# A change to a kernel

A Trainium2 kernel in Tile for eight cores. Each change is traced through the code before it is run; then its result is given, and at the end why.

## The inputs

From the reference program:

~~~python
D_MODEL = 1024
BATCH = 1
SEQ = 512
DEPTH = 2
CHUNK = 64
N_META = 16
Q_BLOCK = 128
PAD = Q_BLOCK - N_META
N_A_LAYERS = DEPTH // 2
N_B_LAYERS = DEPTH - N_A_LAYERS
RMS_EPS = 1e-6
GN_EPS = 1e-5
ROPE_THETA = 10000.0
MASK_VALUE = -1e30
RET_HEADS = 4
RET_QK_DIM = D_MODEL // RET_HEADS
RET_V_DIM = 2 * D_MODEL // RET_HEADS
RET_IN = 2 * RET_HEADS * RET_QK_DIM + 2 * RET_HEADS * RET_V_DIM
MLA_HEADS = 8
MLA_NOPE = 128
MLA_ROPE = 64
MLA_V = 128
MLA_Q_RANK = 768
MLA_KV_RANK = 512
FFN_HIDDEN = ((8 * D_MODEL + 3 * 256 - 1) // (3 * 256)) * 256
kernel_name = "yoco_retention_mla_meta_chunk_causal_trunk"
_drawn_inputs = setup_float32
def setup_float32(seed: int = 0) -> dict:
    key = jax.random.key(0)
    ks = jax.random.split(key, 24)
    f32 = jnp.float32
    res = (2 * DEPTH) ** -0.5
    def w(k, shape, fan_in, scale=1.0):
        return jax.random.normal(k, shape, f32) * (fan_in ** -0.5) * scale
    def gain(k, shape):
        return 1.0 + 0.02 * jax.random.normal(k, shape, f32)
    return {
        "x": jax.random.normal(ks[0], (BATCH, SEQ, D_MODEL), f32),
        "meta": jax.random.normal(ks[1], (N_META, D_MODEL), f32),
        "norm_mix_g": gain(ks[2], (DEPTH, D_MODEL)),
        "norm_ffn_g": gain(ks[3], (DEPTH, D_MODEL)),
        "ret_w_in": w(ks[4], (N_A_LAYERS, D_MODEL, RET_IN), D_MODEL),
        "ret_gn_g": gain(ks[5], (N_A_LAYERS, RET_HEADS * RET_V_DIM)),
        "ret_w_o": w(ks[6], (N_A_LAYERS, RET_HEADS * RET_V_DIM, D_MODEL), RET_HEADS * RET_V_DIM, res),
        "mla_norm_kv_g": gain(ks[7], (D_MODEL,)),
        "mla_w_kv_a": w(ks[8], (D_MODEL, MLA_KV_RANK + MLA_ROPE), D_MODEL),
        "mla_kv_a_norm_g": gain(ks[9], (MLA_KV_RANK,)),
        "mla_w_kv_b": w(ks[10], (MLA_KV_RANK, MLA_HEADS * (MLA_NOPE + MLA_V)), MLA_KV_RANK),
        "mla_w_q_a": w(ks[11], (N_B_LAYERS, D_MODEL, MLA_Q_RANK), D_MODEL),
        "mla_q_a_norm_g": gain(ks[12], (N_B_LAYERS, MLA_Q_RANK)),
        "mla_w_q_b": w(ks[13], (N_B_LAYERS, MLA_Q_RANK, MLA_HEADS * (MLA_NOPE + MLA_ROPE)), MLA_Q_RANK),
        "mla_w_o": w(ks[14], (N_B_LAYERS, MLA_HEADS * MLA_V, D_MODEL), MLA_HEADS * MLA_V, res),
        "ffn_w1": w(ks[15], (DEPTH, D_MODEL, FFN_HIDDEN), D_MODEL),
        "ffn_w3": w(ks[16], (DEPTH, D_MODEL, FFN_HIDDEN), D_MODEL),
        "ffn_w2": w(ks[17], (DEPTH, FFN_HIDDEN, D_MODEL), FFN_HIDDEN, res),
        "final_g": gain(ks[18], (D_MODEL,)),
    }
def setup_float32(seed=0):
    import zlib
    import numpy as np
    out = dict(_drawn_inputs(seed))
    spreads = {}
    factors = {'norm_mix_g': 4.311,
     'norm_ffn_g': 5.255,
     'ret_gn_g': 8.0,
     'mla_norm_kv_g': 8.0,
     'mla_kv_a_norm_g': 8.0,
     'mla_q_a_norm_g': 8.0,
     'final_g': 2.907}
    for name, (base, spread) in spreads.items():
        noise = np.random.default_rng([zlib.crc32(name.encode()), seed]).standard_normal(out[name].shape)
        drawn = base * np.exp(spread * noise) if base else spread * noise
        out[name] = __import__('jax').numpy.asarray(drawn.astype(out[name].dtype))
    for name, factor in factors.items():
        out[name] = (out[name] * factor).astype(out[name].dtype)
    return out
def setup_inputs():
    return {k: jnp.asarray(v).astype(jnp.bfloat16) for k, v in setup_float32(0).items()}
~~~

## The kernel

This version passes the check below. Parts that the changes do not touch are left out, as marked.

~~~python
import math
from contextlib import ExitStack
import numpy as np
import concourse.bass as bass
from concourse import mybir
from concourse.kernels.custom_comms import mesh
G8 = [list(range(8))]
ALL = ("core_a", "core_b", "hbm")
F32 = mybir.dt.float32
F16 = mybir.dt.float16
BF = mybir.dt.bfloat16
I32 = mybir.dt.int32
AF = mybir.ActivationFunctionType
ALU = mybir.AluOpType
AX = mybir.AxisListType
SYNC = mybir.DependencyInfo(mybir.DependencyClass.Sync, mybir.DependencyReason.DATA)
def input_shard_spec():
    return {
        "ffn_w1": (None, None, ALL),
        "ffn_w3": (None, None, ALL),
        "ffn_w2": (None, ALL, None),
        "mla_w_kv_b": (None, ALL),
        "mla_w_q_b": (None, None, ALL),
        "mla_w_o": (None, ALL, None),
        "ret_gn_g": (None, ALL),
        "ret_w_o": (None, ALL, None),
    }
def _tables():
    def rope(dim):
        inv = (1.0 / (np.float32(10000.0) ** (np.arange(0, dim, 2, dtype=np.float32) / np.float32(dim)))).astype(np.float32)
        ang = np.arange(528, dtype=np.float32)[:, None] * inv[None, :]
        return np.cos(ang).astype(np.float32).T, np.sin(ang).astype(np.float32).T
# ... lines 33 to 53 left out
def kernel(tc, ins, outs):
# ... lines 55 to 60 left out
    with ExitStack() as stack:
# ... lines 62 to 65 left out
        ET = mybir.EngineType
        stack.enter_context(tc.manual_schedule(engines={ET.PE, ET.DVE, ET.Activation, ET.Pool, ET.SP}))
        def T(shape, dt, name):
            return sb.tile(shape, dt, name=name)
        def W(shape, dt, tag, bufs=1):
            return wk.tile(shape, dt, name=tag, tag=tag, bufs=bufs)
        def mm_ps():
            return pm.tile([128, 512], F32, tag="mm", name="mm")
        def tp_ps(dt=F16):
            return pt.tile([128, 1024], dt, tag="tp", name="tp")
        load = {"a": 0}
        def pick(cols):
            load["a"] = 1 - load["a"]
            return "a" if load["a"] else "d"
        def evict(out_, in_, cols=256):
            if pick(cols) == "a":
                nc.scalar.copy(out_, in_)
            else:
                nc.vector.tensor_copy(out=out_, in_=in_)
        def evict_scaled(out_, in_, scale, cols=256):
            if pick(cols) == "a":
                nc.scalar.activation(out_, in_, AF.Copy, scale=scale)
            else:
                nc.vector.tensor_scalar(out=out_, in0=in_, scalar1=scale, scalar2=None, op0=ALU.mult)
        pe_ns = [0.0]
        last_mm = [None]
        def matmul(out_, lhsT, rhs, start, stop):
            cols = 1
            for s in out_.shape[1:]:
                cols *= s
            pe_ns[0] += max(25.0, cols / 1.95)
            last_mm[0] = nc.tensor.matmul(out_, lhsT=lhsT, rhs=rhs, start=start, stop=stop)
        def transpose(out_, in_, ident):
            cols = out_.shape[-1]
            pe_ns[0] += max(30.0, cols / 1.95)
            last_mm[0] = nc.tensor.transpose(out_, in_, ident)
        wz = T([128, 512], BF, "wz")
        nc.vector.memset(wz[:], 0.0)
        def warm(n, cols=512):
            ps = mm_ps()
            for _ in range(n):
                nc.tensor.matmul(ps[:, 0:cols], lhsT=wz[:, 0:128], rhs=wz[:, 0:cols], start=True, stop=True)
        pending = []
        dma_at = [0.0]
        ffw = []
        done = set()
        def pump(now):
            if not pending and len(ffw) == 1 and {"ffn00", "ffn01"} <= done:
                ffw.append(load_ffn(1))
            while pending and now >= dma_at[0] and (pending[0][3] is None or pending[0][3] in done):
                o_, i_, ns, _ = pending.pop(0)
                d = nc.sync.dma_start(out=o_, in_=i_)
                if last_mm[0] is not None:
                    tc.add_manual_dep(d.ins, last_mm[0].ins.name, SYNC, reason="load pacing")
                dma_at[0] = max(dma_at[0], now) + (0.9 if now < 15000 else 2.5) * ns
        class Wait:
            def __init__(self, lat=0.0, hi=False, cond=None, stage=False):
                self.lat, self.hi, self.cond, self.stage = lat, hi, cond, stage
        GO = Wait()
        def drive(gens):
            st = [{"g": g, "ready": 0.0, "hi": False, "cond": None, "stage": 0, "i": i} for i, g in enumerate(gens)]
            now = 0.0
            while st:
                ok = [s for s in st if s["cond"] is None or s["cond"]()]
                rd = [s for s in ok if s["ready"] <= now]
                if not rd:
                    gap = min(s["ready"] for s in ok) - now
                    if gap > 300 and len(st) == 2:
                        warm(int(gap * 0.5 / 262) + 1)
                    now += gap
                    pump(now)
                    continue
                s = min(rd, key=lambda s: (not s["hi"], s["stage"], s["i"]))
                pe_ns[0] = 0.0
                try:
                    w = next(s["g"])
                except StopIteration:
                    st.remove(s)
                    continue
                now += pe_ns[0]
                s["ready"] = now + w.lat
                s["hi"], s["cond"] = w.hi, w.cond
                s["stage"] += w.stage
                pump(now)
        NO = [34, 32]
        ya = [T([128, 8, 1024], BF, "ya%d" % h) for h in range(2)]
        flat = [t[:].rearrange("p a c -> p (a c)") for t in ya]
        gat = [T([128, 8, 10 * n], F16, "gat%d" % n) for n in NO]
        xb = [T([128, 128 * n], F16, "xb%d" % n) for n in NO]
        hg = [[xb[h][:, 32 * n * c : 32 * n * c + 32 * n] for c in range(2)] for h, n in enumerate(NO)]
        a2a = [[xb[h][:, 32 * n * c : 32 * n * c + 32 * n] for c in range(2, 4)] for h, n in enumerate(NO)]
        rg = [T([128, 8, 3 * n], F32, "rg%d" % n) for n in NO]
        st_all = [T([128, 8, 6], F32, "sta0"), T([128, 8, 4], F32, "sta1")]
# ... lines 159 to 161 left out
        def exchange(out_ap, in_ap, **kw):
            s = cc.sems[slot[0]]
            slot[0] += 1
            inc = cc.remote_dma_broadcast_einops(out_ap, in_ap, remote_sem=s, **kw)
            cc.wait_inc(s, inc, acquire=[out_ap])
        dma = nc.sync.dma_start
        x = ins["x"][0]
        xt = [W([128, 1024], BF, "src%d%d" % (i // 2, i % 2)) for i in range(4)]
        xm = T([16, 1024], BF, "xm")
        idh = T([128, 128], F16, "idh")
        GR = {}
        g_all = T([62, 128], BF, "g_all")
        row = 0
        gsrc = []
        for nm, ap, n in [
            ("mix", ins["norm_mix_g"].rearrange("l (a b) -> (l a) b", b=128), 16),
            ("gn", ins["ret_gn_g"][0].rearrange("(a b) -> a b", b=128), 2),
            ("ffn", ins["norm_ffn_g"].rearrange("l (a b) -> (l a) b", b=128), 16),
            ("kv", ins["mla_norm_kv_g"].rearrange("(a b) -> a b", b=128), 8),
            ("kva", ins["mla_kv_a_norm_g"].rearrange("(a b) -> a b", b=128), 4),
            ("qa", ins["mla_q_a_norm_g"][0].rearrange("(a b) -> a b", b=128), 6),
            ("fin", ins["final_g"].rearrange("(a b) -> a b", b=128), 8),
        ]:
            GR[nm] = (row, n)
            gsrc.append((g_all[row : row + n, :], ap))
            row += n
        ng = row
        for nm in ("mix", "ffn"):
            a0 = GR[nm][0]
            GR[nm + "0"], GR[nm + "1"] = (a0, 8), (a0 + 8, 8)
        g_mix0 = T([8, 128], BF, "g_mix0")
        nc.gpsimd.dma_start(out=g_mix0[:], in_=ins["norm_mix_g"][0].rearrange("(a b) -> a b", b=128))
        nc.scalar.dma_start(out=idh[:], in_=t_id[:, :])
        dma(out=xt[0][:], in_=x[0:128, :])
        nc.scalar.dma_start(out=xm[:], in_=ins["meta"][:, :])
        dma(out=xt[1][:], in_=x[128:256, :])
        pid = nc.sync.partition_id()
        hd = pid // 2
        w_in = ins["ret_w_in"][0]
        def W_load(name, ap, kt, cols, step=8):
            step = min(step, kt)
            t = T([128, kt, cols], BF, name)
            v = ap.rearrange("(k p) c -> p k c", p=128)
            for k in range(0, kt, step):
                dma(out=t[:, k : k + step, :], in_=v[:, k : k + step, :])
            return t
        wqk = W_load("wqk", w_in[:, bass.ds((pid % 2) * 1024 + hd * 256, 256)], 8, 256, 4)
        rcs = T([128, 2, 528], F16, "rcs")
        dma(out=rcs[:], in_=t_ret[:, :, :])
        wv = W_load("wv", w_in[:, bass.ds(pid * 256 + 2048, 256)], 8, 256)
        dma(out=xt[2][:], in_=x[256:384, :])
        dma(out=xt[3][:], in_=x[384:512, :])
        dec = T([128, 512], F32, "dec")
        dma(out=dec[:], in_=t_dec[bass.ds(pid, 1), :, :].rearrange("o p c -> (o p) c"))
        decm = T([16, 528], F32, "decm")
        dma(out=decm[:], in_=t_decm[bass.ds(pid, 1), :, :].rearrange("o p c -> (o p) c"))
        for o_, i_ in gsrc:
            nc.gpsimd.dma_start(out=o_, in_=i_)
        wg = W_load("wg", w_in[:, bass.ds(pid * 256 + 4096, 256)], 8, 256)
        wro = W_load("wro", ins["ret_w_o"][0], 2, 1024)
        xo = T([66, 1024], BF, "xo")
        dma(out=xo[0:32, :], in_=x[bass.ds(pid * 32, 32), :])
        dma(out=xo[32:34, :], in_=ins["meta"][bass.ds(pid * 2, 2), :])
        dma(out=xo[34:66, :], in_=x[bass.ds(pid * 32 + 256, 32), :])
        own_cs = T([128, 66], F32, "own_cs")
        dma(out=own_cs[:], in_=t_own[bass.ds(pid, 1), :, :].rearrange("o p c -> (o p) c"))
        def later(out_, in_, nbytes, need=None):
            pending.append((out_, in_, nbytes / 330.0, need))
        def later_w(name, ap, kt, cols, alloc=None, step=2, pool=sb, at=None):
            if at is None:
                t = pool.tile([128, kt, alloc or cols], BF, name=name)
            else:
                t = flat[at[0]][:, at[1] : at[1] + kt * (alloc or cols)].rearrange("p (k c) -> p k c", k=kt)
            v = ap.rearrange("(k p) c -> p k c", p=128)
            for k in range(0, kt, step):
                later(t[:, k : k + step, 0:cols], v[:, k : k + step, :], 256.0 * step * cols)
            return t
        def load_ffn(l):
            a = later_w("w1", ins["ffn_w1"][l], 8, 352, step=2, pool=wk)
            b = later_w("w3", ins["ffn_w3"][l], 8, 352, step=2, pool=wk)
            c = W([128, 3, 1024], BF, "w2")
            for k in range(2):
                later(c[:, k, :], ins["ffn_w2"][l, 128 * k : 128 * k + 128, :], 262144.0)
            later(c[0:96, 2, :], ins["ffn_w2"][l, 256:352, :], 196608.0)
            return a, b, c
# ... lines 247 to 255 left out
        idb = T([128, 128], BF, "idb")
# ... lines 257 to 276 left out
        gT = T([128, 64], F32, "gT")
        gT0 = T([128, 8], F32, "gT0")
        def g_of(nm):
            a, n = GR[nm]
            return gT[:, a : a + n]
        def newton_rsqrt(v, n, tag, p=128):
            y, a = W([p, n], F32, "nry" + tag), W([p, n], F32, "nra" + tag)
            nc.vector.tensor_scalar(out=y[:].bitcast(I32), in0=v.bitcast(I32), scalar1=-0.5, scalar2=float(0x5F1FFFF9), op0=ALU.mult, op1=ALU.add)
            for c0, c1 in ((0.703952253, 2.38924456), (0.5, 3.0)):
                nc.vector.scalar_tensor_tensor(out=a[:], in0=y[:], scalar=-c0, in1=y[:], op0=ALU.mult, op1=ALU.mult)
                nc.vector.tensor_tensor(out=a[:], in0=a[:], in1=v, op=ALU.mult)
                nc.vector.scalar_tensor_tensor(out=y[:], in0=a[:], scalar=c0 * c1, in1=y[:], op0=ALU.add, op1=ALU.mult)
            return y
        def bc_mid(ap2, k):
            return ap2.unsqueeze(1).to_broadcast([128, k, ap2.shape[1]])
        def bc_last(ap2, n):
            return ap2.unsqueeze(2).to_broadcast([128, ap2.shape[1], n])
        NT = [272, 256]
        coff = [0, 272]
        A2A_NS, A2A_GAP, STAT_NS = 1900.0, 900.0, 2000.0
        def tok_tiles(half):
            return [(0, 128), (1, 128), (4, 16)] if half == 0 else [(2, 128), (3, 128)]
        def tcol(i):
            return 256 if i == 4 else 128 * (i % 2)
        hT = [T([128, 8, 34], F32, "hT0"), T([128, 8, 32], F32, "hT1")]
        hnT = [T([128, 8, n], F16, "hnT%d" % n) for n in NT]
        qT = [T([128, 2, 272], F16, "qT0"), T([128, 2, 256], F16, "qT1")]
        kT = [T([128, 2, 272], F16, "kT0"), T([128, 2, 256], F16, "kT1")]
        Vt = T([128, 5, 256], F16, "Vt")
        sg = T([128, 5, 256], F16, "sg")
        KT = T([128, 528], F16, "KT")
        KR = T([64, 528], F16, "KR")
        VV = T([128, 5, 128], F16, "VV")
        vpid = nc.vector.partition_id()
        vpb = (vpid // 2) * 2
        def mean_rstd(half, sqs, tag="", vr=None):
# ... lines 313 to 332 left out
        def pre_gain(dst, h, g):
            nc.vector.tensor_tensor(out=dst, in0=h, in1=bc_last(g, h.shape[2]), op=ALU.mult)
        def view8(t, w):
            if len(t.shape) == 3:
                t = t[:].rearrange("p r c -> p (r c)")
            return t[:, 0 : 8 * w].rearrange("p (r c) -> p r c", r=8)
# ... lines 339 to 355 left out
        def apply(dst, t, rstd):
            nc.vector.tensor_tensor(out=dst, in0=t[:], in1=bc_mid(rstd, t.shape[1]), op=ALU.mult)
        def out_proj(half, n, nk, lhs, rhs):
            N = 8 * n
            per = 512 // N
            parts = []
            for c in range(2):
                src = W([128, 8, 4, n], F16, "src%d%d" % (half, c))
                for i, d in enumerate(range(4 * c, 4 * c + 4, per)):
                    ps = mm_ps()
                    for e in range(per):
                        for k in range(nk):
                            matmul(ps[:, e * N : e * N + N], lhs(k, d + e), rhs(k), k == 0, k == nk - 1)
                    pv = ps[:, 0 : per * N].rearrange("p (d s t) -> p s d t", s=8, t=n)
                    o_ = src[:, :, d - 4 * c : d - 4 * c + per, :]
                    if i % 2 == 0:
                        nc.scalar.copy(o_, pv)
                    else:
                        nc.vector.tensor_copy(out=o_, in_=pv)
                    if d + per < 4 * c + 4:
                        yield GO
                dst = view8(a2a[half][c], 4 * n)
                exchange(dst, src[:].rearrange("p s d t -> p s (d t)"), rearrange="R p S c -> S p R c")
                parts.append(dst)
                if c == 0:
                    yield GO
            yield Wait(A2A_NS, hi=True, stage=True)
            return parts
        def norm_gather(half, n, gname, red):
            g = g_of(gname)
            X = []
            def consume(c, h, cs):
                hn = W([128, 4, n], F16, "hn%d%d" % (half, c))
                pre_gain(hn[:], h, g[:, cs])
                def send():
                    dst = view8(hg[half][c], 4 * n)
                    exchange(dst, hn[:].rearrange("p d t -> p (d t)"), repeat="R p f -> S p R f")
                    X.append(dst.rearrange("p r (d t) -> p r d t", t=n))
                return send
            sq = yield from absorb(half, n, red, consume)
            rstd = mean_rstd(half, [(sq, 1024.0)])
            yield Wait(2000, hi=True)
            rd = view8(rg[half], n)
            exchange(rd, rstd[:], repeat="R p f -> S p R f")
            yield Wait(300, stage=True)
            return (lambda k: X[k // 4][:, :, k % 4, :]), rd
        xst = [None, None]
        def prep(half):
            n = NT[half]
            tiles = tok_tiles(half)
            if half == 0:
                tp = tp_ps(BF)
                transpose(tp[:, 0:8], g_mix0[:], idb[0:8, 0:8])
                nc.vector.tensor_copy(out=gT0[:], in_=tp[:, 0:8])
                x_squares(0)
            for d in range(8):
                warm(1, 256)
                if d == 4 and half == 0:
                    x_rstd(0)
                tp = tp_ps(BF)
                for ti, (i, p) in enumerate(tiles):
                    src = xm if i == 4 else xt[i]
                    transpose(tp[:, tcol(i) : tcol(i) + p], src[:, 128 * d : 128 * d + 128], idb[0:p, 0:p])
                evict_scaled(hnT[half][:, d, :], tp[:, 0:n], gT0[:, d : d + 1], n)
                yield GO
            done.add("prep%d" % half)
        def x_squares(half):
            for ti, (i, p) in enumerate(tok_tiles(half)):
                src = xm[:] if i == 4 else xt[i][:]
                s = ss[half][0:p, ti : ti + 1]
                if ti % 2 == 0:
                    nc.scalar.activation(junk_a[0:p, :], src, AF.Square, accum_out=s)
                else:
                    nc.vector.scalar_tensor_tensor(out=junk_d[0:p, :], in0=src, scalar=1.0, in1=src, op0=ALU.mult, op1=ALU.mult, accum_out=s)
        def x_rstd(half):
            tiles = tok_tiles(half)
            nt = len(tiles)
            s = ss[half]
            nc.vector.tensor_scalar(out=s[:], in0=s[:], scalar1=1.0 / 1024, scalar2=1e-6, op0=ALU.mult, op1=ALU.add)
            rs = newton_rsqrt(s[:], nt, "x%d" % half)
            dgs = T([128, nt, 128], F16, "dgx%d" % half)
            for ti, (i, p) in enumerate(tiles):
                nc.vector.tensor_scalar(out=dgs[0:p, ti, 0:p], in0=idh[0:p, 0:p], scalar1=rs[0:p, ti : ti + 1], scalar2=None, op0=ALU.mult)
            xst[half] = rs, dgs
        def tables(half, dgs):
            n = NT[half]
            ps = mm_ps()
            for ti, (i, p) in enumerate(tok_tiles(half)):
                matmul(ps[:, tcol(i) : tcol(i) + p], ones_b[0:p, :], dgs[0:p, ti, 0:p], True, True)
            tab = T([128, 2, n], F16, "tab%d" % half)
            nc.vector.tensor_tensor(out=tab[:], in0=rcs[:, :, coff[half] : coff[half] + n], in1=bc_mid(ps[:, 0:n], 2), op=ALU.mult)
            return tab
        def retention(half):
            n = NT[half]
            tiles = tok_tiles(half)
            if half:
                yield Wait(cond=lambda: "v0" in done)
            yield from prep(half)
            rs, dgs = xst[half]
            raw = W([128, 2, n], F16, "raw%d" % half, 2)
            tab = tables(half, dgs) if half else None
            for m in range(2):
                ps = mm_ps()
                for k in range(8):
                    matmul(ps[:, 0:n], wqk[:, k, 128 * m : 128 * m + 128], hnT[half][:, k, :], k == 0, k == 7)
                nc.scalar.copy(raw[:, m, :], ps[:, 0:n])
                if m == 0 and half == 0:
                    x_squares(1)
                yield GO
            tab = tab or tables(half, dgs)
            cos, sin = tab[:, 0, :], tab[:, 1, :]
            t = W([128, 4, n], F16, "rt%d" % half)
            own = W([128, 2, n], F16, "raw%d" % half, 2)
            nc.vector.tensor_tensor(out=t[:, 0, :], in0=raw[:, 0, :], in1=cos, op=ALU.mult)
            nc.vector.tensor_tensor(out=t[:, 1, :], in0=raw[:, 1, :], in1=sin, op=ALU.mult)
            nc.vector.tensor_tensor(out=t[:, 2, :], in0=raw[:, 0, :], in1=sin, op=ALU.mult)
            nc.vector.tensor_tensor(out=t[:, 3, :], in0=raw[:, 1, :], in1=cos, op=ALU.mult)
            nc.vector.tensor_tensor(out=own[:, 0, :], in0=t[:, 0, :], in1=t[:, 1, :], op=ALU.subtract)
            nc.vector.tensor_tensor(out=own[:, 1, :], in0=t[:, 2, :], in1=t[:, 3, :], op=ALU.add)
            qk = view8(xb[half], 2 * n)
            exchange(qk, own[:].rearrange("p a t -> p (a t)"), repeat="R p f -> S p R f")
            done.add("x%d" % half)
            o_sb = W([128, 3, 256], F32, "ft%d" % half)
            if half == 0:
                x_rstd(1)
            else:
                yield Wait(cond=lambda: "core0" in done)
            for ti, (i, p) in enumerate(tiles):
                ps = mm_ps()
                for k in range(8):
                    matmul(ps[0:p, 0:256], hnT[half][:, k, tcol(i) : tcol(i) + p], wv[:, k, :], k == 0, k == 7)
                nc.scalar.activation(Vt[0:p, i, :], ps[0:p, 0:256], AF.Copy, scale=rs[0:p, ti : ti + 1])
                yield GO
            done.add("v%d" % half)
            def gate(ti):
                i, p = tiles[ti]
                ps = mm_ps()
                for k in range(8):
                    matmul(ps[0:p, 0:256], hnT[half][:, k, tcol(i) : tcol(i) + p], wg[:, k, :], k == 0, k == 7)
                nc.scalar.activation(sg[0:p, i, :], ps[0:p, 0:256], AF.Silu, scale=rs[0:p, ti : ti + 1])
            if half:
                gate(0)
                yield GO
                gate(1)
                yield GO
            else:
                yield Wait(cond=lambda: "x1" in done)
                tp = tp_ps(BF)
                transpose(tp[:, 0:ng], g_all[0:ng, :], idb[0:ng, 0:ng])
                nc.vector.tensor_copy(out=gT[:, 0:ng], in_=tp[:, 0:ng])
                tpx = tp_ps(BF)
                for d in range(8):
                    transpose(tpx[:, 66 * d : 66 * d + 66], xo[:, 128 * d : 128 * d + 128], idb[0:66, 0:66])
                tv = tpx[:, 0:528].rearrange("p (d t) -> p d t", t=66)
                nc.scalar.copy(hT[0][:], tv[:, :, 0:34])
                nc.scalar.copy(hT[1][:], tv[:, :, 34:66])
            for i_, d_ in ((0, qT[half]), (1, kT[half])):
                nc.vector.tensor_copy(out=d_[:].rearrange("p a t -> p (a t)"), in_=qk[:, bass.ds(vpb + i_, 1), :].rearrange("p a c -> p (a c)"))
            done.add("qk%d" % half)
            q0 = 256 * half
            scs = {}
            ps = mm_ps()
            for k in range(2):
                matmul(ps[0:16, 0:n], kT[0][:, k, 256:272], qT[half][:, k, :], k == 0, k == 1)
            scm = T([16, n], F16, "scm%d" % half)
            nc.vector.tensor_tensor(out=scm[:], in0=ps[0:16, 0:n], in1=decm[:, coff[half] : coff[half] + n], op=ALU.mult)
            for j in range(2 * half + 2):
                lo = max(128 * j, q0)
                w = q0 + 256 - lo
                ps = mm_ps()
                for k in range(2):
                    matmul(ps[:, 0:w], kT[j // 2][:, k, 128 * (j % 2) : 128 * (j % 2) + 128], qT[half][:, k, lo - q0 : 256], k == 0, k == 1)
                s = T([128, w], F16, "sc%d_%d" % (half, j))
                nc.vector.tensor_tensor(out=s[:], in0=ps[:, 0:w], in1=dec[:, lo - 128 * j : lo - 128 * j + w], op=ALU.mult)
                scs[j] = (s, lo)
                yield GO
            for ti, (i, p) in enumerate(tiles):
                ps = mm_ps()
                last = i == 4
                matmul(ps[0:p, 0:256], scm[:, tcol(i) : tcol(i) + p], Vt[0:16, 4, :], True, last)
                if not last:
                    for j in range(i + 1):
                        s, lo = scs[j]
                        matmul(ps[:, 0:256], s[:, 128 * i - lo : 128 * i - lo + 128], Vt[:, j, :], False, j == i)
                bs = W([128, 6], F32, "bs%d" % half, 2)
                nc.vector.bn_stats(out=bs[0:p, :], in_=ps[0:p, 0:256])
                nc.vector.bn_aggr(out=st[half][0:p, 2 * ti : 2 * ti + 2], in_=bs[0:p, :])
                nc.scalar.copy(o_sb[0:p, ti, :], ps[0:p, 0:256])
                yield GO
            exchange(st_all[half][:], st[half][:], repeat="R p f -> S p R f")
            done.add("core%d" % half)
            if half == 0:
                for ti in range(3):
                    gate(ti)
                    yield Wait(0, hi=True)
            yield Wait(STAT_NS if half else 0.0, hi=True)
            nt = len(tiles)
            s0 = st_all[half][:, bass.ds(vpb, 1), :].rearrange("p a (t b) -> p (a t) b", b=2)
            s1 = st_all[half][:, bass.ds(vpb + 1, 1), :].rearrange("p a (t b) -> p (a t) b", b=2)
            mu, df, va = W([128, nt], F32, "mu%d" % half), W([128, nt], F32, "df%d" % half), W([128, nt], F32, "va%d" % half)
            sm = W([128, nt, 2], F32, "smv%d" % half)
            nc.vector.tensor_tensor(out=df[:], in0=s0[:, :, 0], in1=s1[:, :, 0], op=ALU.subtract)
            nc.vector.tensor_tensor(out=sm[:], in0=s0, in1=s1, op=ALU.add)
            nc.vector.scalar_tensor_tensor(out=df[:], in0=df[:], scalar=0.25, in1=df[:], op0=ALU.mult, op1=ALU.mult)
            nc.vector.tensor_scalar(out=mu[:], in0=sm[:, :, 0], scalar1=0.5, scalar2=None, op0=ALU.mult)
            nc.vector.scalar_tensor_tensor(out=va[:], in0=sm[:, :, 1], scalar=0.5, in1=df[:], op0=ALU.mult, op1=ALU.add)
            nc.vector.tensor_scalar(out=va[:], in0=va[:], scalar1=1e-5, scalar2=None, op0=ALU.add)
            gr = newton_rsqrt(va[:], nt, "g%d" % half)
            act = W([128, 3, 256], F16, "fa%d" % half)
            actT = T([128, 2, 8, NO[half]], F16, "actT%d" % half)
            gg = g_of("gn")
            for ti, (i, p) in enumerate(tiles):
                t = W([128, 256], F16, "gnt%d" % half, 2)
                nc.vector.tensor_scalar(out=t[0:p, :], in0=o_sb[0:p, ti, :], scalar1=mu[0:p, ti : ti + 1], scalar2=gr[0:p, ti : ti + 1], op0=ALU.subtract, op1=ALU.mult)
                nc.vector.tensor_tensor(out=act[0:p, ti, :], in0=t[0:p, :], in1=sg[0:p, i, :], op=ALU.mult)
            yield Wait(3300, hi=True)
            for ti, (i, p) in enumerate(tiles):
                tp = tp_ps()
                for v in range(2):
                    transpose(tp[:, 128 * v : 128 * v + p], act[0:p, ti, 128 * v : 128 * v + 128], idh[0:p, 0:p])
                for v in range(2):
                    if i == 4:
                        o_ = actT[:, v, :, 32:34]
                        i_ = tp[:, 128 * v : 128 * v + 16].rearrange("p (r t) -> p r t", t=2)
                    else:
                        r0 = 4 * (i % 2)
                        o_ = actT[:, v, r0 : r0 + 4, 0:32]
                        i_ = tp[:, 128 * v : 128 * v + 128].rearrange("p (r t) -> p r t", t=32)
                    evict_scaled(o_, i_, gg[:, v : v + 1], p)
            yield Wait(800, hi=True)
            return (yield from out_proj(half, NO[half], 2, lambda k, d: wro[:, k, 128 * d : 128 * d + 128], lambda k: actT[:, k, :, :]))
        def ffn(half, n, l, X):
            yield Wait(cond=lambda: len(ffw) > l)
            X, R = X
            w1, w3, w2 = ffw[l]
            N = 8 * n
            a = W([128, 3, N], F16, "fa%d" % half)
            ft = W([128, 6, N], F16, "ft%d" % half)
            for m in range(3):
                c = 128 if m < 2 else 96
                u1, u3 = mm_ps(), mm_ps()
                for k in range(8):
                    matmul(u1[0:c, 0:N], w1[:, k, 128 * m : 128 * m + c], X(k), k == 0, k == 7)
                v1, s, v3 = [ft[:, 3 * (m % 2) + z, :].rearrange("p (r t) -> p r t", t=n) for z in range(3)]
                nc.vector.tensor_tensor(out=v1[0:c], in0=u1[0:c, 0:N].rearrange("p (r t) -> p r t", t=n), in1=R[0:c], op=ALU.mult)
                nc.scalar.activation(s[0:c], v1[0:c], AF.Silu)
                for k in range(8):
                    matmul(u3[0:c, 0:N], w3[:, k, 128 * m : 128 * m + c], X(k), k == 0, k == 7)
                nc.vector.tensor_tensor(out=v3[0:c], in0=u3[0:c, 0:N].rearrange("p (r t) -> p r t", t=n), in1=R[0:c], op=ALU.mult)
                nc.vector.tensor_tensor(out=a[0:c, m, :].rearrange("p (r t) -> p r t", t=n), in0=s[0:c], in1=v3[0:c], op=ALU.mult)
                if m < 2:
                    yield GO
            if l == 0 and half == 1:
                nc.scalar.activation(junk_a[0:1, 0:1], ones_f[0:1, 0:1], AF.Exp)
            yield Wait(600)
            red = yield from out_proj(
                half, n, 3,
                lambda k, d: w2[0 : (128 if k < 2 else 96), k, 128 * d : 128 * d + 128],
                lambda k: a[0 : (128 if k < 2 else 96), k, :],
            )
            done.add("ffn%d%d" % (l, half))
            return red
        def partner_cols():
            if "partner" not in done:
                done.add("partner")
                nc.vector.tensor_copy(out=wkva[:, :, 576:608], in_=wkva[:, :, 544:576])
                nc.vector.tensor_copy(out=wkva[:, :, 608:640], in_=wkva[:, :, 512:544])
                nc.vector.tensor_copy(out=wqb[:, :, 192:224], in_=wqb[:, :, 160:192])
                nc.vector.tensor_copy(out=wqb[:, :, 224:256], in_=wqb[:, :, 128:160])
        def mla_a(half, red):
            n = NO[half]
            partner_cols()
            hq, hk = W([128, 8, n], F16, "hq%d" % half), W([128, 8, n], F16, "hk%d" % half)
            def consume(c, h, cs):
                pre_gain(hk[:, cs, :], h, g_of("kv")[:, cs])
                pre_gain(hq[:, cs, :], h, g_of("mix1")[:, cs])
            sq = yield from absorb(half, n, red, consume)
            yield Wait(700, hi=True)
            rstd = mean_rstd(half, [(sq, 1024.0)], "a")
            vr = W([128, n], F32, "vr%d" % half)
            nc.vector.tensor_tensor(out=vr[:], in0=rstd[:], in1=rstd[:], op=ALU.mult)
            pk = mm_ps()
            for m in range(5):
                for k in range(8):
                    matmul(pk[:, m * n : m * n + n], wkva[:, k, 128 * m : 128 * m + 128], hk[:, k, :], k == 0, k == 7)
            c = W([128, 10, n], F16, "c%d" % half)
            kx = W([128, 3, n], F32, "kx%d" % half)
            pkv = pk[:, 0 : 5 * n].rearrange("p (m t) -> p m t", t=n)
            pre_gain(c[:, 6:10, :], pkv[:, 0:4, :], g_of("kva"))
            s4, s6 = W([128, 4, n], BF, "sq%d0" % half), W([128, 6, n], BF, "sq%d1" % half)
            nc.scalar.activation(s4[:], pkv[:, 0:4, :], AF.Square)
            pq = mm_ps()
            for m in range(6):
                for k in range(8):
                    matmul(pq[:, m * n : m * n + n], wqa[:, k, 128 * m : 128 * m + 128], hq[:, k, :], k == 0, k == 7)
            pqv = pq[:, 0 : 6 * n].rearrange("p (m t) -> p m t", t=n)
            pre_gain(c[:, 0:6, :], pqv, g_of("qa"))
            exchange(gat[half][:], c[:].rearrange("p m t -> p (m t)"), repeat="R p f -> S p R f")
            nc.scalar.activation(s6[:], pqv, AF.Square)
            o0 = 34 * half
            kr = W([128, n], F32, "kr%d" % half)
            t1, t2 = W([64, n], F32, "kr1%d" % half), W([64, n], F32, "kr2%d" % half)
            nc.vector.tensor_tensor(out=kr[:], in0=pkv[:, 4, :], in1=rstd[:], op=ALU.mult)
            nc.vector.tensor_tensor(out=t1[:], in0=kr[0:64, :], in1=own_cs[0:64, o0 : o0 + n], op=ALU.mult)
            nc.vector.tensor_tensor(out=t2[:], in0=kr[64:128, :], in1=own_cs[64:128, o0 : o0 + n], op=ALU.mult)
            nc.vector.memset(kx[64:128, 2, :], 0.0)
            nc.vector.tensor_tensor(out=kx[0:64, 2, :], in0=t1[:], in1=t2[:], op=ALU.add)
            yield Wait(400, hi=True)
            r2 = mean_rstd(half, [(s4, 512.0), (s6, 768.0)], vr=vr)
            nc.vector.tensor_tensor(out=kx[:, 0:2, :], in0=r2[:].rearrange("p (a t) -> p a t", t=n), in1=bc_mid(rstd[:], 2), op=ALU.mult)
            yield Wait(1700)
            return half, kx
        scale = 192.0 ** -0.5
        def mla_attn(half, C):
# ... lines 670 to 672 left out
            C = gat[half][:].rearrange("p r (m t) -> p r m t", t=n)
# ... lines 674 to 698 left out
            def v3(ap):
                return ap.rearrange("p (r t) -> p r t", t=32)
# ... lines 701 to 775 left out
            for tt in range(2):
                Tq = 2 * half + tt
                eT = eTs[tt]
                po = mm_ps()
                matmul(po[:, 0:128], VV[0:16, 4, :], eT[0:16, 4, :], True, False)
                for j in range(Tq + 1):
                    matmul(po[:, 0:128], VV[:, j, :], eT[:, j, :], False, j == Tq)
                evict(oT[:, 128 * tt : 128 * tt + 128], po[:, 0:128], 128)
            yield Wait(400, hi=True)
            return (yield from out_proj(half, 32, 1, lambda k, d: wo[:, 128 * d : 128 * d + 128], lambda k: oT[:]))
        def final(half, red):
            t = W([128, 8, 32], F32, "na%d0" % half)
            tps = [mm_ps(), mm_ps()]
            def consume(c, h, cs):
                pre_gain(t[:, cs, :], h, g_of("fin")[:, cs])
            sq = yield from absorb(half, 32, red, consume)
            yield Wait(500, hi=True)
            pst = mm_ps()
            for k in range(8):
                matmul(pst[0:32, 0:1], sq[:, k, :], ones_b[:, 0:1], k == 0, k == 7)
            v = W([32, 1], F32, "fv%d" % half)
            nc.vector.tensor_scalar(out=v[:], in0=pst[0:32, 0:1], scalar1=1.0 / 1024, scalar2=1e-6, op0=ALU.mult, op1=ALU.add)
            for d in range(8):
                transpose(tps[d // 4][0:32, 128 * (d % 4) : 128 * (d % 4) + 128], t[:, d, :], idf[:])
            rf = newton_rsqrt(v[:], 1, "f%d" % half, 32)
            yo = W([32, 1024], BF, "junka" if half else "junkd")
            nc.scalar.activation(yo[:, 0:512], tps[0][0:32, :], AF.Copy, scale=rf[0:32, 0:1])
            nc.vector.tensor_scalar(out=yo[:, 512:1024], in0=tps[1][0:32, :], scalar1=rf[0:32, 0:1], scalar2=None, op0=ALU.mult)
            yield Wait(2500, hi=True)
            yg = ya[half][0:32]
            exchange(yg, yo[:], repeat="R p f -> S p R f")
            nc.sync.dma_start(out=out[0, 256 * half : 256 * half + 256, :].rearrange("(r p) c -> p r c", p=32), in_=yg)
        def program(half):
            red = yield from retention(half)
            X = yield from norm_gather(half, NO[half], "ffn0", red)
            red = yield from ffn(half, NO[half], 0, X)
            C = yield from mla_a(half, red)
            red = yield from mla_attn(half, C)
            X = yield from norm_gather(half, 32, "ffn1", red)
            red = yield from ffn(half, 32, 1, X)
            yield from final(half, red)
        warm(10)
        drive([program(0), program(1)])
~~~

## The check

Each version is built for the chip and then run in the instruction-level simulator with its race detector on. The run must end, and the outputs must be finite and agree with the reference within bounds. A version can fail by a data race, a semaphore race, a deadlock, NaN or inf, wrong values, a read of memory that it has not written, or a refusal by the build. The simulator fills memory that was never written with NaN and refuses most reads of bytes that still belong to an earlier tile. Tile gives a tile its slot at its first write; tiles of one tag take their slots in the order in which the code first writes them, while other ready work may be reordered; a deadlock over slots is found when the kernel is built. The race detector takes semaphore waits and drains, with what follows from them, as order. Queue order serves between TensorE's matmuls and transposes, except in the row-tile case below; on another engine it does not order a compute instruction's write after an earlier compute instruction's read, whatever the distance. It also counts as data races, when nothing orders them, two engines on one PSUM bank and 32-partition quadrant, reads included; two matmuls from different row tiles of one tiling mode into one bank and quadrant; and two Pool instructions in which different Q7 cores both read or both write the same 16 partitions, the cores being counted from each operand's start partition. A wait on an engine's compute instruction covers its earlier compute instructions. Most reads of SBUF or PSUM bytes last written under another tensor's name are refused, padding included.

## Change 1, to the kernel above

~~~diff
--- before.py
+++ after.py
@@ -118,13 +118,18 @@
                 if last_mm[0] is not None:
                     tc.add_manual_dep(d.ins, last_mm[0].ins.name, SYNC, reason="load pacing")
                 dma_at[0] = max(dma_at[0], now) + (0.9 if now < 15000 else 2.5) * ns
+        def flush():
+            while pending:
+                o_, i_, ns, _ = pending.pop(0)
+                d = nc.sync.dma_start(out=o_, in_=i_)
+                tc.add_manual_dep(d.ins, last_mm[0].ins.name, SYNC, reason="load pacing")
         class Wait:
             def __init__(self, lat=0.0, hi=False, cond=None, stage=False):
                 self.lat, self.hi, self.cond, self.stage = lat, hi, cond, stage
         GO = Wait()
         def drive(gens):
             st = [{"g": g, "ready": 0.0, "hi": False, "cond": None, "stage": 0, "i": i} for i, g in enumerate(gens)]
-            now = 0.0
+            now = 14000.0
             while st:
                 ok = [s for s in st if s["cond"] is None or s["cond"]()]
                 rd = [s for s in ok if s["ready"] <= now]
@@ -135,7 +140,7 @@
                     now += gap
                     pump(now)
                     continue
-                s = min(rd, key=lambda s: (not s["hi"], s["stage"], s["i"]))
+                s = min(rd, key=lambda s: (not s["hi"], s["ready"] if s["hi"] else 0.0, s["stage"], s["i"]))
                 pe_ns[0] = 0.0
                 try:
                     w = next(s["g"])
@@ -206,11 +211,11 @@
                 dma(out=t[:, k : k + step, :], in_=v[:, k : k + step, :])
             return t
         wqk = W_load("wqk", w_in[:, bass.ds((pid % 2) * 1024 + hd * 256, 256)], 8, 256, 4)
+        dma(out=xt[2][:], in_=x[256:384, :])
+        dma(out=xt[3][:], in_=x[384:512, :])
         rcs = T([128, 2, 528], F16, "rcs")
         dma(out=rcs[:], in_=t_ret[:, :, :])
         wv = W_load("wv", w_in[:, bass.ds(pid * 256 + 2048, 256)], 8, 256)
-        dma(out=xt[2][:], in_=x[256:384, :])
-        dma(out=xt[3][:], in_=x[384:512, :])
         dec = T([128, 512], F32, "dec")
         dma(out=dec[:], in_=t_dec[bass.ds(pid, 1), :, :].rearrange("o p c -> (o p) c"))
         decm = T([16, 528], F32, "decm")
@@ -400,25 +405,27 @@
             yield Wait(300, stage=True)
             return (lambda k: X[k // 4][:, :, k % 4, :]), rd
         xst = [None, None]
-        def prep(half):
+        def prep(half, fill=()):
             n = NT[half]
             tiles = tok_tiles(half)
             if half == 0:
                 tp = tp_ps(BF)
                 transpose(tp[:, 0:8], g_mix0[:], idb[0:8, 0:8])
                 nc.vector.tensor_copy(out=gT0[:], in_=tp[:, 0:8])
-                x_squares(0)
+            fill = list(fill)
             for d in range(8):
-                warm(1, 256)
-                if d == 4 and half == 0:
-                    x_rstd(0)
+                if half == 0:
+                    warm(1, 256)
+                elif d in (1, 3, 5) and fill:
+                    fill.pop(0)()
                 tp = tp_ps(BF)
                 for ti, (i, p) in enumerate(tiles):
                     src = xm if i == 4 else xt[i]
                     transpose(tp[:, tcol(i) : tcol(i) + p], src[:, 128 * d : 128 * d + 128], idb[0:p, 0:p])
-                evict_scaled(hnT[half][:, d, :], tp[:, 0:n], gT0[:, d : d + 1], n)
-                yield GO
-            done.add("prep%d" % half)
+                if half or d % 2:
+                    nc.scalar.activation(hnT[half][:, d, :], tp[:, 0:n], AF.Copy, scale=gT0[:, d : d + 1])
+                else:
+                    nc.vector.tensor_scalar(out=hnT[half][:, d, :], in0=tp[:, 0:n], scalar1=gT0[:, d : d + 1], scalar2=None, op0=ALU.mult)
         def x_squares(half):
             for ti, (i, p) in enumerate(tok_tiles(half)):
                 src = xm[:] if i == 4 else xt[i][:]
@@ -445,24 +452,27 @@
             tab = T([128, 2, n], F16, "tab%d" % half)
             nc.vector.tensor_tensor(out=tab[:], in0=rcs[:, :, coff[half] : coff[half] + n], in1=bc_mid(ps[:, 0:n], 2), op=ALU.mult)
             return tab
-        def retention(half):
+        def vproj(half, ti):
+            i, p = tok_tiles(half)[ti]
+            ps = mm_ps()
+            for k in range(8):
+                matmul(ps[0:p, 0:256], hnT[half][:, k, tcol(i) : tcol(i) + p], wv[:, k, :], k == 0, k == 7)
+            return ps
+        def v_evict(half, ti, ps):
+            i, p = tok_tiles(half)[ti]
+            nc.scalar.activation(Vt[0:p, i, :], ps[0:p, 0:256], AF.Copy, scale=xst[half][0][0:p, ti : ti + 1])
+        def qk_proj(half):
             n = NT[half]
-            tiles = tok_tiles(half)
-            if half:
-                yield Wait(cond=lambda: "v0" in done)
-            yield from prep(half)
-            rs, dgs = xst[half]
             raw = W([128, 2, n], F16, "raw%d" % half, 2)
-            tab = tables(half, dgs) if half else None
             for m in range(2):
                 ps = mm_ps()
                 for k in range(8):
                     matmul(ps[:, 0:n], wqk[:, k, 128 * m : 128 * m + 128], hnT[half][:, k, :], k == 0, k == 7)
                 nc.scalar.copy(raw[:, m, :], ps[:, 0:n])
-                if m == 0 and half == 0:
-                    x_squares(1)
-                yield GO
-            tab = tab or tables(half, dgs)
+            return raw
+        def rope_send(half, raw):
+            n = NT[half]
+            tab = tables(half, xst[half][1])
             cos, sin = tab[:, 0, :], tab[:, 1, :]
             t = W([128, 4, n], F16, "rt%d" % half)
             own = W([128, 2, n], F16, "raw%d" % half, 2)
@@ -474,19 +484,49 @@
             nc.vector.tensor_tensor(out=own[:, 1, :], in0=t[:, 2, :], in1=t[:, 3, :], op=ALU.add)
             qk = view8(xb[half], 2 * n)
             exchange(qk, own[:].rearrange("p a t -> p (a t)"), repeat="R p f -> S p R f")
-            done.add("x%d" % half)
+            return qk
+        qkx = [None, None]
+        def qk_copy(half):
+            for i_, d_ in ((0, qT[half]), (1, kT[half])):
+                nc.vector.tensor_copy(out=d_[:].rearrange("p a t -> p (a t)"), in_=qkx[half][:, bass.ds(vpb + i_, 1), :].rearrange("p a c -> p (a c)"))
+        def start():
+            prep(0)
+            x_squares(0)
+            raw = qk_proj(0)
+            x_rstd(0)
+            vps = []
+            fills = [lambda: vps.append(vproj(0, 0)), lambda: qkx.__setitem__(0, rope_send(0, raw)), lambda: vps.append(vproj(0, 1))]
+            prep(1, fills)
+            vps.append(vproj(0, 2))
+            for ti in range(3):
+                v_evict(0, ti, vps[ti])
+            x_squares(1)
+            raw1 = qk_proj(1)
+            pump(10000.0)
+            x_rstd(1)
+            tp = tp_ps(BF)
+            transpose(tp[:, 0:ng], g_all[0:ng, :], idb[0:ng, 0:ng])
+            nc.vector.tensor_copy(out=gT[:, 0:ng], in_=tp[:, 0:ng])
+            tpx = tp_ps(BF)
+            for d in range(8):
+                transpose(tpx[:, 66 * d : 66 * d + 66], xo[:, 128 * d : 128 * d + 128], idb[0:66, 0:66])
+            tv = tpx[:, 0:528].rearrange("p (d t) -> p d t", t=66)
+            nc.scalar.copy(hT[0][:], tv[:, :, 0:34])
+            nc.scalar.copy(hT[1][:], tv[:, :, 34:66])
+            return raw1
+        def retention(half, raw):
+            n = NT[half]
+            tiles = tok_tiles(half)
+            rs = xst[half][0]
+            if half == 0:
+                qk_copy(0)
+            else:
+                qkx[1] = rope_send(1, raw)
+                yield Wait(cond=lambda: "core0" in done)
+                for ti in range(2):
+                    v_evict(1, ti, vproj(1, ti))
+                    yield GO
             o_sb = W([128, 3, 256], F32, "ft%d" % half)
-            if half == 0:
-                x_rstd(1)
-            else:
-                yield Wait(cond=lambda: "core0" in done)
-            for ti, (i, p) in enumerate(tiles):
-                ps = mm_ps()
-                for k in range(8):
-                    matmul(ps[0:p, 0:256], hnT[half][:, k, tcol(i) : tcol(i) + p], wv[:, k, :], k == 0, k == 7)
-                nc.scalar.activation(Vt[0:p, i, :], ps[0:p, 0:256], AF.Copy, scale=rs[0:p, ti : ti + 1])
-                yield GO
-            done.add("v%d" % half)
             def gate(ti):
                 i, p = tiles[ti]
                 ps = mm_ps()
@@ -498,20 +538,7 @@
                 yield GO
                 gate(1)
                 yield GO
-            else:
-                yield Wait(cond=lambda: "x1" in done)
-                tp = tp_ps(BF)
-                transpose(tp[:, 0:ng], g_all[0:ng, :], idb[0:ng, 0:ng])
-                nc.vector.tensor_copy(out=gT[:, 0:ng], in_=tp[:, 0:ng])
-                tpx = tp_ps(BF)
-                for d in range(8):
-                    transpose(tpx[:, 66 * d : 66 * d + 66], xo[:, 128 * d : 128 * d + 128], idb[0:66, 0:66])
-                tv = tpx[:, 0:528].rearrange("p (d t) -> p d t", t=66)
-                nc.scalar.copy(hT[0][:], tv[:, :, 0:34])
-                nc.scalar.copy(hT[1][:], tv[:, :, 34:66])
-            for i_, d_ in ((0, qT[half]), (1, kT[half])):
-                nc.vector.tensor_copy(out=d_[:].rearrange("p a t -> p (a t)"), in_=qk[:, bass.ds(vpb + i_, 1), :].rearrange("p a c -> p (a c)"))
-            done.add("qk%d" % half)
+                qk_copy(1)
             q0 = 256 * half
             scs = {}
             ps = mm_ps()
@@ -569,19 +596,15 @@
                 nc.vector.tensor_scalar(out=t[0:p, :], in0=o_sb[0:p, ti, :], scalar1=mu[0:p, ti : ti + 1], scalar2=gr[0:p, ti : ti + 1], op0=ALU.subtract, op1=ALU.mult)
                 nc.vector.tensor_tensor(out=act[0:p, ti, :], in0=t[0:p, :], in1=sg[0:p, i, :], op=ALU.mult)
             yield Wait(3300, hi=True)
+            tp = tp_ps()
             for ti, (i, p) in enumerate(tiles):
-                tp = tp_ps()
                 for v in range(2):
-                    transpose(tp[:, 128 * v : 128 * v + p], act[0:p, ti, 128 * v : 128 * v + 128], idh[0:p, 0:p])
+                    transpose(tp[:, v * n + tcol(i) : v * n + tcol(i) + p], act[0:p, ti, 128 * v : 128 * v + 128], idh[0:p, 0:p])
+            for v in range(2):
+                evict_scaled(actT[:, v, :, 0:32], tp[:, v * n : v * n + 256].rearrange("p (r t) -> p r t", t=32), gg[:, v : v + 1])
+            if half == 0:
                 for v in range(2):
-                    if i == 4:
-                        o_ = actT[:, v, :, 32:34]
-                        i_ = tp[:, 128 * v : 128 * v + 16].rearrange("p (r t) -> p r t", t=2)
-                    else:
-                        r0 = 4 * (i % 2)
-                        o_ = actT[:, v, r0 : r0 + 4, 0:32]
-                        i_ = tp[:, 128 * v : 128 * v + 128].rearrange("p (r t) -> p r t", t=32)
-                    evict_scaled(o_, i_, gg[:, v : v + 1], p)
+                    evict_scaled(actT[:, v, :, 32:34], tp[:, v * n + 256 : v * n + 272].rearrange("p (r t) -> p r t", t=2), gg[:, v : v + 1])
             yield Wait(800, hi=True)
             return (yield from out_proj(half, NO[half], 2, lambda k, d: wro[:, k, 128 * d : 128 * d + 128], lambda k: actT[:, k, :, :]))
         def ffn(half, n, l, X):
@@ -618,6 +641,7 @@
         def partner_cols():
             if "partner" not in done:
                 done.add("partner")
+                flush()
                 nc.vector.tensor_copy(out=wkva[:, :, 576:608], in_=wkva[:, :, 544:576])
                 nc.vector.tensor_copy(out=wkva[:, :, 608:640], in_=wkva[:, :, 512:544])
                 nc.vector.tensor_copy(out=wqb[:, :, 192:224], in_=wqb[:, :, 160:192])
@@ -805,8 +829,8 @@
             yg = ya[half][0:32]
             exchange(yg, yo[:], repeat="R p f -> S p R f")
             nc.sync.dma_start(out=out[0, 256 * half : 256 * half + 256, :].rearrange("(r p) c -> p r c", p=32), in_=yg)
-        def program(half):
-            red = yield from retention(half)
+        def program(half, raw):
+            red = yield from retention(half, raw)
             X = yield from norm_gather(half, NO[half], "ffn0", red)
             red = yield from ffn(half, NO[half], 0, X)
             C = yield from mla_a(half, red)
@@ -814,5 +838,6 @@
             X = yield from norm_gather(half, 32, "ffn1", red)
             red = yield from ffn(half, 32, 1, X)
             yield from final(half, red)
-        warm(10)
-        drive([program(0), program(1)])
+        warm(6)
+        raw1 = start()
+        drive([program(0, None), program(1, raw1)])
~~~

### Trace

1. The hunks in order.
 - `flush()`: issues every `pending` load on the SP queue, ignoring `need`.
 - `drive`: the clock starts at 14000, and among `hi` generators the earliest ready goes first.
 - Loads of `xt[2]`, `xt[3]` move ahead of `rcs` and `wv`.
 - `prep`: takes `fill` thunks, has no yields, always evicts to ACT for half 1, and drops `done.add("prep..")`.
 - `retention` is split into `vproj`, `v_evict`, `qk_proj`, `rope_send`, `qk_copy` and `start()`. Touched: PSUM tags `mm` and `tp`, tags `raw0/1` and `rt0/1`, `xb`, `gT`, `hT`, `Vt`. The entries `x%d`, `v%d`, `qk%d` of `done` go.
 - Group-norm transposes share one `tp` tile per half.
 - `partner_cols` calls `flush()`.
 - `program` takes `raw`; `warm(10)` becomes `warm(6)`; `start()` runs before `drive`.

2. `flush` needs `last_mm[0]` non-None; by `partner_cols` many matmuls are traced. Every load it pops is traced before `nc.vector.tensor_copy(out=wkva[:, :, 576:608], ...)`, so Tile sees write before read. Each depends only on an earlier matmul, which gives no cycle.

3. Does the new clock leave a weight unissued at its first read? `ffn` checks only `len(ffw) > l`, not that the DMAs were issued. `pump` sends about one load per expiry of `dma_at`. The factor is 2.5 from 15000 on, where previously 15000 model ns ran at 0.9.
 A `w1` or `w3` piece is 256*2*352 = 180224 bytes, 546 ns, so 1365 ns at factor 2.5. There are 4 + 4 such pieces, then 3 for `w2` (794, 794 and 596 ns, times 2.5).

4. The clock by hand for half 0, assuming nothing precedes these eleven loads.
 - `pump(10000.0)` sends load 1, with `dma_at` 10491.
 - Scores with meta, 2*139, plus j=0, 2*131: now 14541, load 2, `dma_at` 15033. j=1: 14672.
 - Output tiles: 14935, 15328 (load 3, `dma_at` 16693), 15459.
 - Gates of 1050 each: 16510, 17560 (load 4, `dma_at` 18925), 18610. Then `Wait(3300)`, ready near 21910.
 - Half 1 fills in: `tables` 131, `vproj` to 19791 (load 5), 20841, gate to 21891 (load 6), 22941.
 - Half 0 transposes, about 324: 23265 (load 7), ready 24065.
 - `out_proj`, 279 per d: load 8 near 24871, load 9 near 26266, end near 26545, then `A2A_NS` to 28445 (load 10, `dma_at` near 30430).
 - `norm_gather` adds at least 2000 and 300, so `ffn` starts no earlier than about 31000.
 All of `w1` and `w3` are traced by about 24900. Load 11 goes out around 30500 or soon after, while the first `w2` read comes only after some 48 matmuls, about 6700 ns. The margin is several microseconds.

5. Could other weights come ahead in `pending`, or carry a `need` whose name has gone? The printed `later_w` and `load_ffn` pass no `need`. The lines that queue the first loads are left out. An entry blocked behind the FFN loads is released by `flush` before the first MLA weight is read.

6. The second FFN load needs `not pending` and both of `ffn00`, `ffn01`. After `flush`, `pending` is empty, so the condition is met no later than before. Loading takes 8*1365 plus about 5500, near 16500 ns from `ffn01`. Half 0 must by then pass `mla_a`, attention, `out_proj` and the norm exchange, and `w2` is read 6000 ns later still. Part of that span is left out (`mla_attn`), but the 2.5 factor already applied there.

7. Can `ok` be empty in `min(s["ready"] for s in ok)`? Program 1 waits for `core0`, while program 0 has no condition until `ffn`. `ffw[0]` exists; for l=1, program 1 goes on to add `ffn01`, and `pump` then appends. The waits on `v0` and `x1` are removed with their adds; no printed line still tests them.

8. PSUM slots in `start()`. After the `warm` tiles of prep(0), the mm order is qk m0, qk m1, `vps[0]` (d=1), `tables` (d=3), `vps[1]` (d=5), `vps[2]`, then `qk_proj(1)`. The three `vps` tiles stay live until `v_evict`, which ACT reaches after its prep(1) evictions.
 Can PE wait on ACT while ACT waits on PE? At d=5, `vps[1]` needs a slot besides `vps[0]` and the `tables` tile, and DVE frees the latter after its product. Three slots suffice even without that release. `final` first writes `pst`, then `tps[0]` and `tps[1]`, and may fit with fewer than three slots only if slots recycle. The pool size is left out. With only two slots d=5 would lock; eight banks shared with `tp` leave room for more, though no printed line gives the number.

9. DVE and ACT order in `start`. DVE: the `gT0` copy, even-d evictions of prep(0), squares, `x_rstd(0)`, rope for half 0, squares for half 1, `x_rstd(1)`, `gT`. ACT: odd-d evictions, squares, `raw` copies, prep(1) evictions, `v_evict`, and so on. `rope_send(0)` needs `dgs`, set by `x_rstd(0)` before `prep(1, fills)`. `v_evict` reads `xst[0][0]`, set there too. Nothing earlier on either queue waits on something later on PE.

10. Tiles and first reads. `raw0` and `raw1` have two slots each, one for `raw` and one for `own`. `gT0` is written in prep(0) before half 1 uses it. `gT` and `hT` are now written in `start()`, ahead of every reader. `xt[i]` shares tags `src..` with `out_proj`; its last reads, prep and `x_squares`, all lie in `start()`. `qkx[1]` is assigned at the top of `retention(1)` and read by `qk_copy(1)` after the gates.

11. Remote overwrite of `xb`. `qk` spans 8*544 = 4352 columns of `xb[0]`, which is all 128*34, so a later `a2a` from a peer lands on it. A peer sends only after `st_all`, including this core's statistics. Those derive from `qT` and `kT`, both copied from `qk` before. The chain of waits survives for both halves. Each exchange still takes a fresh `cc.sems[slot[0]]`, identically on every core.

12. Shared group-norm tile. For n=272, columns run 0..272 and 272..544 of 1024 fp16, inside one 2 KiB bank. Starts and widths are even, so the two-slot writes of a 2-byte transpose that the Trainium skill describes fall on aligned words. `tcol` gives 0, 128, 256, so `"p (r t) -> p r t", t=32` over 256 columns yields rank r = 4*(i%2)+..., as before, and 256..272 gives the two meta tokens per rank. Half 1 fills 0..512. ACT and DVE evictions touch the same bank; Tile serializes two engines in one bank of a tensor, so there is no collision.

13. Weighing. No printed line leads to a fault. The riskiest new access is the first read of `w1`/`w2` under slower pacing; the count in step 4 closes it with a few microseconds to spare, subject to the unseen queue order. Next is the three live `vps` banks. If it failed, an unwritten weight read would come first, then a slot deadlock. The forecast is a pass.

Verdict before the run: it passes the check (chance of passing: 76 in 100).

### Result

The version passed the check.

## Why change 1 passed

A near version read memory that it had not written, or went out of bounds:

~~~text
concourse.bass_interp.WorkerFailure: Worker process crashed during simulation: 1 (exit code 1), 3 (exit code 1), 4 (exit code 1), 5 (exit code 1), 6 (exit code 1), 7 (exit code 1)
Worker 1 raised RuntimeError: Attempt to read data for sbuf tensor ya1_111 (id: 8) accessed memory that's partially uninitialized
(The other workers' errors are in this exception's `raised`, and on stderr.)
~~~

From that version to this one:

~~~diff
--- before.py
+++ after.py
@@ -119,4 +119,9 @@
                     tc.add_manual_dep(d.ins, last_mm[0].ins.name, SYNC, reason="load pacing")
                 dma_at[0] = max(dma_at[0], now) + (0.9 if now < 15000 else 2.5) * ns
+        def flush():
+            while pending:
+                o_, i_, ns, _ = pending.pop(0)
+                d = nc.sync.dma_start(out=o_, in_=i_)
+                tc.add_manual_dep(d.ins, last_mm[0].ins.name, SYNC, reason="load pacing")
         class Wait:
             def __init__(self, lat=0.0, hi=False, cond=None, stage=False):
@@ -125,5 +130,5 @@
         def drive(gens):
             st = [{"g": g, "ready": 0.0, "hi": False, "cond": None, "stage": 0, "i": i} for i, g in enumerate(gens)]
-            now = 0.0
+            now = 14000.0
             while st:
                 ok = [s for s in st if s["cond"] is None or s["cond"]()]
@@ -498,4 +503,5 @@
             x_squares(1)
             raw1 = qk_proj(1)
+            pump(10000.0)
             x_rstd(1)
             tp = tp_ps(BF)
@@ -636,4 +642,5 @@
             if "partner" not in done:
                 done.add("partner")
+                flush()
                 nc.vector.tensor_copy(out=wkva[:, :, 576:608], in_=wkva[:, :, 544:576])
                 nc.vector.tensor_copy(out=wkva[:, :, 608:640], in_=wkva[:, :, 512:544])
~~~

The easiest place to break is the first read of an MLA weight. `later_w` only appends to `pending`; a DMA exists once `pump` pops it. Tile orders a read after a write already traced, so a read traced first finds no writer. This follows from the code; the refusal of unwritten bytes is the checker's rule.

The change moves the opening work into `start()`, which yields nothing, so `drive` runs no `pump` and counts no time for it. In the near version the clock then began at `now = 0.0` with that work already traced, so the queue lagged behind the readers. Its message names `ya1_111`, partially uninitialized; `flat` views `ya`, and `later_w` places weights there through `at`. Which weight lies in `ya1` is in left-out lines. The reader is likely a copy in `partner_cols` or a matmul after it.

Here `flush()` at the head of `partner_cols` empties `pending` before `wkva` and `wqb` are first read, whatever the clock says. By the code the other two lines do not make up the lag: `pump(10000.0)` issues one load, and `now = 14000.0` brings the slower factor 2.5 on after 1000 ns of modelled work instead of 15000. Only the four hunks together were run, so their separate shares are not run. In the earlier kernel the same read was protected by the yields of `prep` and `retention`, each followed by `pump`, with no explicit check.

On a chip. No chip run of this version is shown, and a pass in the simulator leaves that open.

The trace in hindsight. The forecast was right. Steps 2 and 5 decided it: every queued load is traced before the copies of `wkva`, so pacing cannot leave an MLA weight unwritten. Step 13 ranks the `w1`/`w2` read as riskiest, while the near run points to a weight in `ya1`.

Step 8 is false: "With only two slots d=5 would lock". At d=5 the `tables` bank is freed by its DVE product, so `vps[1]` can take it; `vps[2]` could then wait for `v_evict(0, 0, ...)`, which needs only `vps[0]`.

Step 4 assumes the eleven FFN loads head the queue; that and step 6's attention span rest on left-out lines. The pass settles both doubts and the `mm` pool's sufficiency.

To carry over. When a change moves work out of a loop whose trips also issue deferred loads, check that each load is traced before its first reader. A flush ahead of that reader guarantees it for the loads already in `pending`; a modelled clock does so only by its count.
